# A change to a kernel

A Trainium2 kernel in Tile for eight cores. Each change is traced through the code before it is run; then its result is given, and at the end why.

## The inputs

From the reference program:

~~~python
D_MODEL = 1024
BATCH = 1
SEQ = 1024
DEPTH = 1
MIX_WIDTH = D_MODEL
RET_HEADS = 4
RET_DK = MIX_WIDTH // (2 * RET_HEADS)
RET_DV = MIX_WIDTH // (2 * RET_HEADS)
RET_WIDTH = RET_HEADS * RET_DV
RET_CHUNK = 128
DIFF_HEADS = 4
DIFF_DQK = MIX_WIDTH // (4 * DIFF_HEADS)
DIFF_DV = 2 * DIFF_DQK
DIFF_WIDTH = DIFF_HEADS * DIFF_DV
Q_BLOCK = 128
IN_SPLITS = [RET_HEADS * RET_DK, RET_HEADS * RET_DK, RET_WIDTH, RET_WIDTH,
             DIFF_HEADS * 2 * DIFF_DQK, DIFF_HEADS * 2 * DIFF_DQK, DIFF_WIDTH]
IN_COLS = sum(IN_SPLITS)
IN_OFFSETS = [int(o) for o in np.cumsum(IN_SPLITS)[:-1]]
PEER_HEADS = 8
PEER_TOPK = 16
N_KEYS = 128
N_EXPERTS = N_KEYS * N_KEYS
PEER_DQ = 256
PEER_TOKEN_BLOCK = 128
RMS_EPS = 1e-6
NEG_INF = -1e30
kernel_name = "hybrid_retnet_diffattn_peer"
_drawn_inputs = setup_float32
def setup_float32(seed: int = 0) -> dict:
    key = jax.random.key(0)
    ks = jax.random.split(key, 13)
    f = jnp.float32
    x = jax.random.normal(ks[0], (BATCH, SEQ, D_MODEL), f)
    norm_mix_g = 1.0 + 0.02 * jax.random.normal(ks[1], (DEPTH, D_MODEL), f)
    w_in = jax.random.normal(ks[2], (DEPTH, D_MODEL, IN_COLS), f) * D_MODEL ** -0.5
    diff_lambda = 0.1 * jax.random.normal(ks[3], (DEPTH, 4, DIFF_DQK), f)
    diff_subln_g = 1.0 + 0.02 * jax.random.normal(ks[4], (DEPTH, DIFF_DV), f)
    w_out = jax.random.normal(ks[5], (DEPTH, MIX_WIDTH, D_MODEL), f) * MIX_WIDTH ** -0.5
    norm_ffn_g = 1.0 + 0.02 * jax.random.normal(ks[6], (DEPTH, D_MODEL), f)
    peer_wq = jax.random.normal(ks[7], (DEPTH, D_MODEL, PEER_HEADS * PEER_DQ), f) * D_MODEL ** -0.5
    peer_subkeys = jax.random.normal(ks[8], (DEPTH, PEER_HEADS, 2, N_KEYS, PEER_DQ // 2), f) * (PEER_DQ // 2) ** -0.5
    peer_u = jax.random.normal(ks[9], (DEPTH, N_EXPERTS, D_MODEL), f) * D_MODEL ** -0.5
    peer_v = jax.random.normal(ks[10], (DEPTH, N_EXPERTS, D_MODEL), f) * PEER_TOPK ** -0.5
    final_norm_g = 1.0 + 0.02 * jax.random.normal(ks[11], (D_MODEL,), f)
    return {"x": x, "norm_mix_g": norm_mix_g, "w_in": w_in, "diff_lambda": diff_lambda,
            "diff_subln_g": diff_subln_g, "w_out": w_out, "norm_ffn_g": norm_ffn_g,
            "peer_wq": peer_wq, "peer_subkeys": peer_subkeys, "peer_u": peer_u,
            "peer_v": peer_v, "final_norm_g": final_norm_g}
def setup_float32(seed=0):
    import zlib
    import numpy as np
    out = dict(_drawn_inputs(seed))
    spreads = {}
    factors = {'diff_lambda': 7.069, 'diff_subln_g': 4.006, 'norm_ffn_g': 9.808, 'final_norm_g': 8.041}
    for name, (base, spread) in spreads.items():
        noise = np.random.default_rng([zlib.crc32(name.encode()), seed]).standard_normal(out[name].shape)
        drawn = base * np.exp(spread * noise) if base else spread * noise
        out[name] = __import__('jax').numpy.asarray(drawn.astype(out[name].dtype))
    for name, factor in factors.items():
        out[name] = (out[name] * factor).astype(out[name].dtype)
    return out
def setup_inputs():
    return {k: jnp.asarray(v).astype(jnp.bfloat16) for k, v in setup_float32(0).items()}
~~~

## The kernel

This version passes the check below. Parts that the changes do not touch are left out, as marked.

~~~python
from contextlib import ExitStack
import numpy as np
import ml_dtypes
import concourse.bass as bass
import concourse.tile as tile
from concourse import mybir
from concourse.replica_groups import get_hbm_peer
F32 = mybir.dt.float32
F16 = mybir.dt.float16
BF = mybir.dt.bfloat16
U16 = mybir.dt.uint16
OP = mybir.AluOpType
AF = mybir.ActivationFunctionType
AX = mybir.AxisListType
GROUPS = [list(range(8))]
SEG = [16 // (a + 1) for a in range(16)]
START = np.cumsum([0] + SEG)[:16]
NCAND = sum(SEG)
BIGNEG = -3.0e38
def input_shard_spec():
    return {}
def _tables():
# ... lines 23 to 53 left out
        idb=np.eye(128).astype(ml_dtypes.bfloat16),
# ... lines 55 to 57 left out
def kernel(tc, ins, outs):
# ... lines 59 to 62 left out
    ET = mybir.EngineType
# ... lines 64 to 66 left out
    V, S, G, T = nc.vector, nc.scalar, nc.gpsimd, nc.tensor
    K = 1024
    def xchg(dst, src, stream, rearrange=None, repeat=None):
        with tc.collective(replica_groups=GROUPS, shared_outs=[dst], sems=1, stream=stream) as cc:
            (recv,) = cc.sems
            inc = cc.remote_dma_broadcast_einops(dst, src, remote_sem=recv, rearrange=rearrange, repeat=repeat)
            cc.wait_inc(recv, inc, acquire=[dst])
    with ExitStack() as es:
        cst = es.enter_context(tc.sbuf_pool(name="cst", bufs=1))
        big = es.enter_context(tc.sbuf_pool(name="big", bufs=1))
        sm = es.enter_context(tc.sbuf_pool(name="sm", bufs=3))
        ph = ExitStack()
        pools = [ph.enter_context(tc.psum_pool(name="psA1", bufs=3)), ph.enter_context(tc.psum_pool(name="psB1", bufs=2))]
        def bt(shape, dt, off, name):
            return big.tile(shape, dt, offset=int(off), name=name)
        def pa(shape, dt, name):
            return pools[0].tile(shape, dt, name=name, tag="a")
        def pb(shape, dt, name):
            return pools[1].tile(shape, dt, name=name, tag="b")
        idf = cst.tile([128, 128], F16, name="idf")
        idb = cst.tile([128, 128], BF, name="idb")
        gmix = cst.tile([128, 8], BF, name="gmix")
        gffn = cst.tile([128, 8], BF, name="gffn")
        xt = [bt([128, 2, 1024], BF, (96 + 4 * q) * K, f"x{q}") for q in range(2)]
        xv = x[0].rearrange("(i e two r) d -> e two r i d", e=2, two=2, r=64)
        def load_x(hf):
            for e in range(2):
                nc.sync.dma_start(
                    out=xt[hf][64 * e:64 * e + 64, :, :],
                    in_=xv[e, bass.ds(spar, 1), :, 2 * hf:2 * hf + 2, :].rearrange("o r i d -> (o r) i d"))
        win = {s: bt([128, 8, 128], BF, (112 + 2 * z) * K, f"win{s}") for z, s in enumerate((1, 5, 0, 4))}
        wvg = bt([128, 8, 3, 128], BF, 120 * K, "wvg")
        wv = w_in[0].rearrange("(k p) (s h c) -> s p k h c", p=128, s=7, h=4)
        wdst = {s: win[s][:] for s in (1, 5, 0, 4)}
        for z, s in enumerate((2, 6, 3)):
            wdst[s] = wvg[:, :, z, :]
        def load_w(s):
            nc.sync.dma_start(out=wdst[s], in_=wv[s, :, :, bass.ds(shead, 1), :].rearrange("p k o c -> p k (o c)"))
        wrm = cst.tile([128, 1], F32, name="wrm")
        G.memset(wrm[:], 0.0)
        S.activation(out=wrm[:], in_=wrm[:], func=AF.Exp)
        nc.scalar.dma_start(out=idb[:], in_=tab["idb"][:, :])
        nc.scalar.dma_start(out=gmix[:], in_=ins["norm_mix_g"][0].rearrange("(k p) -> p k", p=128), allow_slow_non_contiguous=True)
        load_x(0)
        load_x(1)
# ... lines 112 to 114 left out
        ones = cst.tile([128, 128], F16, name="ones")
# ... lines 116 to 129 left out
        negh = cst.tile([128, 16], F32, name="negh")
        G.memset(negh[:], -0.5)
        vv = [bt([128, 4, 2, 130], F16, 138 * K + 2304 * u, f"vv{u}") for u in range(2)]
        G.memset(vv[0][:, :, :, 128:130], 1.0)
        nmw = [[bt([128, 128], F16, 183 * K + 1024 + 256 * (4 * z + i), f"nmw{z}{i}") for i in range(4)] for z in range(2)]
        for z in range(2):
            for i in range(4):
                G.memset(nmw[z][i][:], 0.0)
        for u in range(2):
            kpsrc = tab["kpos"][bass.ds(spid, 1), u, :, :].rearrange("o p j -> (o p) j")
            nc.sync.dma_start(out=kA[u][64:65, :], in_=kpsrc)
            nc.sync.dma_start(out=kB[u][0:1, :], in_=kpsrc)
        causal = bt([128, 2, 2, 128], BF, 128 * K, "causal")
        nc.sync.dma_start(out=causal[:], in_=tab["causal"][bass.ds(spid, 1), :, :, :, :].rearrange("o p z u j -> (o p) z u j"))
        dmask = bt([128, 2, 4, 128], F16, 126 * K, "dmask")
        nc.sync.dma_start(out=dmask[:], in_=tab["dmask"][bass.ds(spid, 1), :, :, :, :].rearrange("o p u d m -> (o p) u d m"))
        dl = cst.tile([128, 4, 64], BF, name="dl")
        nc.sync.dma_start(out=dl[:], in_=ins["diff_lambda"][0:1, :, :].to_broadcast([128, 4, 64]))
        gsub = cst.tile([128, 128], BF, name="gsub")
        nc.sync.dma_start(out=gsub[:], in_=ins["diff_subln_g"][0:1, :].to_broadcast([128, 128]))
        nc.sync.dma_start(out=gffn[:], in_=ins["norm_ffn_g"][0].rearrange("(k p) -> p k", p=128), allow_slow_non_contiguous=True)
        gmf = cst.tile([128, 8], F32, name="gmf")
        V.tensor_copy(out=gmf[:], in_=gmix[:])
        def pow_rstd(dst, n):
            G.tensor_tensor(out=dst, in0=dst, in1=negh[0:n, 0:dst.shape[1]], op=OP.pow)
        ss4 = cst.tile([128, 4], F32, name="ss4")
        rs4 = cst.tile([128, 4], F32, name="rs4")
        rs4h = cst.tile([128, 4], F32, name="rs4h")
        xT = bt([128, 8, 512], F16, 145 * K, "xT")
        rB = bt([128, 512], F32, 165 * K, "rB")
        def xpose(hf):
            ps = pa([128, 8, 2, 128], BF, f"pt{hf}")
            for j in range(2):
                for kt in range(8):
                    T.transpose(ps[:, kt, j, :], xt[hf][:, j, kt * 128:(kt + 1) * 128], idb[:])
            for kt in range(8):
                dst = xT[:, kt, hf * 256:(hf + 1) * 256].rearrange("p (j m) -> p j m", j=2)
                if kt % 8 not in (1, 4, 6):
                    V.tensor_scalar(out=dst, in0=ps[:, kt, :, :], scalar1=gmf[:, kt:kt + 1], scalar2=None, op0=OP.mult)
                else:
                    S.activation(out=dst, in_=ps[:, kt, :, :], func=AF.Copy, scale=gmf[:, kt:kt + 1])
        def norm_sq(js):
            for j in js:
                src = xt[j // 2][:, j % 2, :]
                junk = bt([128, 1024], BF, (167 + 2 * (j % 2)) * K, f"junk{j}")
                if j % 2:
                    S.activation(out=junk[:], in_=src, func=AF.Square, accum_out=ss4[:, j:j + 1])
                else:
                    V.scalar_tensor_tensor(out=junk[:], in0=src, scalar=1.0, in1=src, op0=OP.mult, op1=OP.mult, accum_out=ss4[:, j:j + 1])
        def norms():
            V.tensor_scalar(out=rs4[:], in0=ss4[:], scalar1=1.0 / 1024, scalar2=1e-6, op0=OP.mult, op1=OP.add)
            pow_rstd(rs4[:], 128)
            V.tensor_scalar(out=rs4h[:], in0=rs4[:], scalar1=0.5, scalar2=None, op0=OP.mult)
            pr = pb([128, 4, 128], F32, "prB")
            for j in range(4):
                dg = sm.tile([128, 128], F16, name="dg", bufs=2)
                V.tensor_scalar(out=dg[:], in0=idf[:], scalar1=rs4[:, j:j + 1], scalar2=None, op0=OP.mult)
                T.matmul(pr[:, j, :], ones[:], dg[:], start=True, stop=True)
            S.activation(out=rB[:], in_=pr[:].rearrange("p j m -> p (j m)"), func=AF.Copy)
        kr = [bt([128, 512], F16, (135 + u) * K, f"kr{u}") for u in range(2)]
        qr = bt([128, 512], F16, 137 * K, "qr")
        sil = bt([128, 4, 128], F32, 143 * K, "sil")
        def proj(s):
            ps = pb([128, 512], F32, "pp")
            for kt in range(8):
                T.matmul(ps[:], win[s][:, kt, :], xT[:, kt, :], start=kt == 0, stop=kt == 7)
            if s == 1:
                V.tensor_tensor(out=kr[0][:], in0=ps[:], in1=rB[:], op=OP.mult)
            elif s == 0:
                V.tensor_tensor(out=qr[:], in0=ps[:], in1=rB[:], op=OP.mult)
            elif s == 5:
                V.tensor_tensor(out=kA[0][0:64, :], in0=ps[0:64, :], in1=rB[0:64, :], op=OP.mult)
                return V.tensor_tensor(out=kB[0][64:128, :], in0=ps[64:128, :], in1=rB[64:128, :], op=OP.mult)
            else:
                V.scalar_tensor_tensor(out=qA[0:64, :], in0=ps[0:64, :], scalar=0.125, in1=rB[0:64, :], op0=OP.mult, op1=OP.mult)
                V.scalar_tensor_tensor(out=qB[64:128, :], in0=ps[64:128, :], scalar=0.125, in1=rB[64:128, :], op0=OP.mult, op1=OP.mult)
        def proj_vg(b):
            ps = pb([128, 384], F32, "pp")
            for kt in range(8):
                T.matmul(ps[:], xT[:, kt, b * 128:(b + 1) * 128], wvg[:, kt, :, :].rearrange("p s c -> p (s c)"), start=kt == 0, stop=kt == 7)
            vlast = S.activation(out=vv[0][:, b, :, 0:128], in_=ps[:, 0:256].rearrange("p (s c) -> p s c", s=2), func=AF.Copy, scale=rs4[:, b:b + 1])
            th = sm.tile([128, 128], F32, name="th", bufs=2)
            rg = sm.tile([128, 128], F32, name="rg", bufs=2)
            S.activation(out=th[:], in_=ps[:, 256:384], func=AF.Tanh, scale=rs4h[:, b:b + 1])
            V.tensor_scalar(out=rg[:], in0=ps[:, 256:384], scalar1=rs4[:, b:b + 1], scalar2=None, op0=OP.mult)
            V.scalar_tensor_tensor(out=sil[:, b, :], in0=th[:], scalar=1.0, in1=rg[:], op0=OP.add, op1=OP.mult)
            return vlast
        ysend = bt([128, 8, 2, 64], F16, 161 * K, "ysend")
        yrecv = bt([128, 2, 8, 64], F16, 163 * K, "yrecv")
        nlam = cst.tile([128, 1], F32, name="nlam")
        gsf = cst.tile([128, 128], F32, name="gsf")
        PT, smk = {}, {}
        halves = ((qA, kA, 96), (qB, kB, 32))
        def blk(i):
            return slice(i * 128, (i + 1) * 128)
        psS = {}
        def att_s(i, z):
            n = i + 1
            q_, k_, row = halves[z]
            ps = psS[i, z] = pa([128, 2, 512], F32, "psS")
            for u in range(2):
                if i:
                    T.matmul(ps[:, u, 0:i * 128], q_[:, blk(i)], k_[u][:, 0:i * 128], start=True, stop=True)
                T.matmul(ps[:, u, blk(i)], q_[:, blk(i)], k_[u][:, blk(i)], start=True, stop=False)
                T.matmul(ps[:, u, blk(i)], idb[:], causal[:, 0, u, :], start=False, stop=True)
            with nc.allow_low_precision("row max rounded to fp16"):
                V.tensor_reduce(out=nmw[z][i][:, row:row + 1], in_=ps[:, :, 0:n * 128], axis=AX.XY, op=OP.max, negate=True)
        def att_p(i, z):
            q_, k_, row = halves[z]
            pn = psS[i, z][:, 0, 0:128]
            T.matmul(pn, nmw[z][i][:], idf[:], start=True, stop=True)
            S.activation(out=q_[row:row + 1, blk(i)], in_=psS[i, z][row:row + 1, 0, 0:128], func=AF.Copy)
        def att_t(i, z):
            n = i + 1
            q_, k_, row = halves[z]
            ps = pa([128, 2, 4, 128], F32, "psT")
            for u in range(2):
                for kb in range(n):
                    T.matmul(ps[:, u, kb, :], k_[u][:, blk(kb)], q_[:, blk(i)], start=True, stop=kb != i)
                    if kb == i:
                        T.matmul(ps[:, u, kb, :], idb[:], causal[:, 1, u, :], start=False, stop=True)
            PT[i, z] = bt([128, 2, 4, 128], F16, (96 + 4 * i + 2 * z) * K, f"PT{i}{z}")
            S.activation(out=PT[i, z][:, :, 0:n, :], in_=ps[:, :, 0:n, :], func=AF.Exp)
        def att_r(i):
            n = i + 1
            smk[i] = bt([128, 2, 4, 128], F16, (145, 147, 167, 169)[i] * K, f"smk{i}")
            ps = pa([128, 2, 4, 128], F32, "pr")
            for u in range(2):
                for kb in range(n):
                    T.matmul(ps[:, u, kb, :], kr[u][:, blk(kb)], qr[:, blk(i)], start=True, stop=True)
            V.tensor_tensor(out=smk[i][:, :, 0:n, :], in0=ps[:, :, 0:n, :], in1=dmask[:, :, 3 - i:4, :], op=OP.mult)
        po = {}
        def att_av(i):
            if i % 2:
                t = pa([128, 2, 512], F32, "po")
                po[i], po[i - 1] = t[:, 0, 0:390].rearrange("p (z d) -> p z d", z=3), t[:, 1, 0:390].rearrange("p (z d) -> p z d", z=3)
            kbs = [(u, kb) for u in range(2) for kb in range(i + 1)]
            for z in range(3):
                w = 128 if z == 0 else 129
                for t, (u, kb) in enumerate(kbs):
                    lhs = smk[i] if z == 0 else PT[i, z - 1]
                    T.matmul(po[i][:, z, 0:w], lhs[:, u, kb, :], vv[u][:, kb, min(z, 1), 0:w], start=t == 0, stop=t == len(kbs) - 1)
        def att_norm(g):
            ss = sm.tile([128, 2, 2], F32, name="ssy", bufs=2)
            rs = sm.tile([128, 4], F32, name="rsy", bufs=2)
            rs3 = rs[:].rearrange("p (z j) -> p z j", z=2)
            dys = []
            for j in range(2):
                i = 2 * g + j
                jk = sm.tile([128, 128], F16, name="jk", bufs=2)
                S.activation(out=jk[:], in_=po[i][:, 0, 0:128], func=AF.Square, accum_out=ss[:, 0, j:j + 1])
                rz = sm.tile([128, 2], F32, name="rz")
                V.reciprocal(out=rz[:].unsqueeze(2), in_=po[i][:, 1:3, 128:129])
                V.tensor_tensor(out=rz[:, 1:2], in0=rz[:, 1:2], in1=nlam[:], op=OP.mult)
                dy = sm.tile([128, 128], F32, name="dy", bufs=4)
                V.tensor_scalar(out=dy[:], in0=po[i][:, 1, 0:128], scalar1=rz[:, 0:1], scalar2=None, op0=OP.mult)
                V.scalar_tensor_tensor(out=dy[:], in0=po[i][:, 2, 0:128], scalar=rz[:, 1:2], in1=dy[:], op0=OP.mult, op1=OP.add)
                jk2 = sm.tile([128, 128], F16, name="jk", bufs=2)
                S.activation(out=jk2[:], in_=dy[:], func=AF.Square, accum_out=ss[:, 1, j:j + 1])
                dys.append(dy)
            V.tensor_scalar(out=rs3[:, 0, :], in0=ss[:, 0, :], scalar1=4.0 / 128, scalar2=4e-6, op0=OP.mult, op1=OP.add)
            V.tensor_scalar(out=rs3[:, 1, :], in0=ss[:, 1, :], scalar1=1.0 / 128, scalar2=1e-6, op0=OP.mult, op1=OP.add)
            pow_rstd(rs[:], 128)
            yy = sm.tile([128, 2, 2, 128], F16, name="yy", bufs=2)
            for j in range(2):
                i = 2 * g + j
                V.scalar_tensor_tensor(out=yy[:, 0, j, :], in0=po[i][:, 0, 0:128], scalar=rs3[:, 0, j:j + 1], in1=sil[:, i, :], op0=OP.mult, op1=OP.mult)
                V.scalar_tensor_tensor(out=yy[:, 1, j, :], in0=dys[j][:], scalar=rs3[:, 1, j:j + 1], in1=gsf[:], op0=OP.mult, op1=OP.mult)
            return yy
        def att_yT(g, yy):
            pty = pb([128, 2, 2, 128], F16, "pty")
            for k in range(2):
                for j in range(2):
                    T.transpose(pty[:, k, j, :], yy[:, k, j, :], idf[:])
            V.tensor_copy(out=ysend[:, 4 * g:4 * g + 4, :, :].rearrange("p (j s) k m -> p k j s m", j=2), in_=pty[:].rearrange("p k j (s m) -> p k j s m", s=2))
        uT = [bt([128, 8, 128], BF, 2 * K * (e + 4), f"uT{e}") for e in range(16)]
        uview = ins["peer_u"][0]
        un = {}
        def load_u(e1):
            un[e1] = bt([128, 1024], BF, ((155, 157, 159, 171, 173, 175, 177, 179, 181)[e1 % 9]) * K, f"un{e1}")
            return nc.sync.dma_start(out=un[e1][:], in_=uview[bass.ds(spid * 2048 + e1 * 128, 128), :])
        def upose(e1):
            pt = pb([128, 8, 128], BF, "pu")
            for kt in range(8):
                T.transpose(pt[:, kt, :], un[e1][:, kt * 128:(kt + 1) * 128], idb[:])
            if e1 % 2:
                S.activation(out=uT[e1][:], in_=pt[:], func=AF.Copy)
            else:
                V.tensor_copy(out=uT[e1][:], in_=pt[:])
        lp = bt([128, 2, 64], F32, 183 * K, "lp")
        lsum = sm.tile([128, 2], F32, name="lsum")
        lex = sm.tile([128, 2], F32, name="lex")
        dl4 = dl[:].rearrange("p (a b) d -> p a b d", b=2)
        V.tensor_tensor(out=lp[:], in0=dl4[:, :, 0, :], in1=dl4[:, :, 1, :], op=OP.mult)
        V.tensor_reduce(out=lsum[:], in_=lp[:], axis=AX.X, op=OP.add)
        S.activation(out=lex[:], in_=lsum[:], func=AF.Exp)
        V.scalar_tensor_tensor(out=nlam[:], in0=lex[:, 1:2], scalar=-0.2, in1=lex[:, 0:1], op0=OP.add, op1=OP.subtract)
        V.tensor_scalar(out=gsf[:], in0=gsub[:], scalar1=0.8, scalar2=None, op0=OP.mult)
        gfp = cst.tile([128, 128], BF, name="gfp")
        g8 = cst.tile([8, 128], BF, name="g8")
        rep8 = cst.tile([8, 128], BF, name="rep8")
        blk8 = cst.tile([128, 128], F32, name="blk8")
        gff = cst.tile([128, 8], F32, name="gff")
        V.tensor_copy(out=gff[:], in_=gffn[:])
        norm_sq((1,))
        xpose(0)
        norm_sq((0, 3))
        xpose(1)
        norm_sq((2,))
        norms()
        ups = iter(range(16))
        def up(k=1):
            for _ in range(k):
                upose(next(ups))
        def after(inst, dep):
            tc.add_manual_dep(inst.ins, dep.ins.name, mybir.DependencyInfo(mybir.DependencyClass.Sync, mybir.DependencyReason.DATA), reason="bulk loads follow the key/value exchange")
        remote = [(kr[1][:], kr[0][:]), (kA[1][0:64, :], kA[0][0:64, :]), (kB[1][64:128, :], kB[0][64:128, :]), (vv[1][:], vv[0][:])]
        with tc.manual_schedule(engines={ET.PE, ET.SP}):
            wo = bt([128, 8, 1024], BF, 72 * K, "wo")
            wov = w_out[0].rearrange("(k p) d -> p k d", p=128)
            skn = bt([128, 16, 128], BF, 88 * K, "skn")
            skT = bt([128, 16, 128], BF, 92 * K, "skT")
            wqs = bt([128, 8, 2048], BF, 40 * K, "wqs")
            def load_q(kt):
                nc.sync.dma_start(out=wqs[:, kt, :], in_=wq[0, kt * 128:(kt + 1) * 128, :])
            def load_wo(q):
                return nc.sync.dma_start(out=wo[:, 2 * q:2 * q + 2, :], in_=wov[:, 2 * q:2 * q + 2, :])
            proj(1)
            kdone = proj(5)
            after(load_u(0), kdone)
            for e1 in range(1, 9):
                load_u(e1)
            load_wo(0)
            load_wo(1)
            U = [(3, 0), (3, 1), (2, 0), (2, 1), (1, 0), (1, 1), (0, 0), (0, 1)]
            with tc.collective(replica_groups=GROUPS, shared_outs=[d for d, _ in remote], sems=4, stream="kv") as cc:
                for arm in tc.SwitchCoreId([ET.Pool], n=128):
                    peer = get_hbm_peer(arm.pa)
                    for (d, s_), sem in zip(remote[:3], cc.sems):
                        cc.remote_dma(d, s_, remote_sem=sem, pid=peer.peer_pid, routing_id=peer.peer_routing_id, dma_engine_mask=peer.peer_dma_mask)
# ... lines 370 to 381 left out
                vdone = proj_vg(3)
                for arm in tc.SwitchCoreId([ET.Pool], n=128):
                    peer = get_hbm_peer(arm.pa)
                    cc.remote_dma(vv[1][:], vv[0][:], remote_sem=cc.sems[3], pid=peer.peer_pid, routing_id=peer.peer_routing_id, dma_engine_mask=peer.peer_dma_mask)
                cc.wait_inc(cc.sems[3], 16, acquire=[vv[1][:]])
            after(load_wo(2), vdone)
            load_wo(3)
# ... lines 389 to 397 left out
            att_t(*U[1])
            up()
            att_s(*U[4])
            att_p(*U[3])
            att_t(*U[2])
            att_r(3)
            up()
            load_u(9)
            load_u(10)
# ... lines 407 to 409 left out
            att_t(*U[3])
            up()
            att_s(*U[6])
            att_p(*U[5])
            att_t(*U[4])
            att_r(2)
            up()
            load_u(11)
            load_u(12)
# ... lines 419 to 454 left out
        vt = [bt([128, 1024], BF, 2 * K * e, f"v{e}") for e in range(16)]
        def load_v(e1):
            nc.sync.dma_start(out=vt[e1][:], in_=ins["peer_v"][0][bass.ds(spid * 2048 + e1 * 128, 128), :])
        for e1 in range(4):
            load_v(e1)
        def skpose():
            for q in range(2):
                pt = pb([128, 8, 128], BF, "pu")
                for kt in range(8):
                    T.transpose(pt[:, kt, :], skn[:, q * 8 + kt, :], idb[:])
                V.tensor_copy(out=skT[:, q * 8:q * 8 + 8, :], in_=pt[:])
        with tc.manual_schedule(engines={ET.PE}):
# ... lines 467 to 469 left out
            sx = sm.tile([128, 2], F32, name="sx", bufs=1)
# ... lines 471 to 481 left out
            rx = sm.tile([128, 1], F32, name="rx", bufs=1)
# ... lines 483 to 485 left out
            dgx = sm.tile([128, 128], F16, name="dg", bufs=2)
            V.tensor_scalar(out=dgx[:], in0=idf[:], scalar1=rx[:], scalar2=None, op0=OP.mult)
            xnT = cst.tile([128, 8, 128], F16, name="xnT")
# ... lines 489 to 498 left out
            def q_mm(g):
                ps = pb([128, 4, 128], F32, "pq")
                for j in range(4):
                    hs = g * 4 + j
                    for kt in range(8):
                        T.matmul(ps[:, j, :], wqs[:, kt, hs * 128:(hs + 1) * 128], xnT[:, kt, :], start=kt == 0, stop=kt == 7)
                V.tensor_copy(out=qT[:, g * 4:g * 4 + 4, :], in_=ps[:])
            def s_mm(g):
                ps2 = pb([128, 4, 128], F32, "pq")
                for j in range(4):
                    hs = g * 4 + j
                    T.matmul(ps2[:, j, :], qT[:, hs, :], skT[:, hs, :], start=True, stop=True)
                S.activation(out=Sc[:, g * 4:g * 4 + 4, :], in_=ps2[:], func=AF.Copy)
# ... lines 512 to 528 left out
            idxs = cst.tile([128, 16, 16], U16, name="idxs")
            cand = bt([128, 8, NCAND], F32, 181 * K, "cand")
            ctop = cst.tile([128, 8, 16], F32, name="ctop")
            cpos = cst.tile([128, 8, 16], U16, name="cpos")
            W3 = cst.tile([128, 3, 8, 16], F16, name="W3")
            WT = cst.tile([128, 3, 128], F16, name="WT")
            def topk():
                for hs in range(16):
                    S2 = sm.tile([128, 128], F32, name="S2", bufs=2)
# ... lines 538 to 542 left out
                idf16 = sm.tile([128, 16, 16], F16, name="idf16", bufs=1)
# ... lines 544 to 554 left out
                for h in range(8):
                    c2 = sm.tile([128, NCAND], F32, name="c2", bufs=2)
# ... lines 557 to 561 left out
                ce = sm.tile([128, 8, 16], F32, name="ce", bufs=1)
                V.tensor_tensor(out=ce[:], in0=ctop[:], in1=ctop[:, :, 0:1].to_broadcast([128, 8, 16]), op=OP.subtract)
                S.activation(out=ce[:], in_=ce[:], func=AF.Exp)
                csum = sm.tile([128, 8], F32, name="csum", bufs=1)
                V.tensor_reduce(out=csum[:], in_=ce[:], axis=AX.X, op=OP.add)
                crec = sm.tile([128, 8], F32, name="crec", bufs=1)
                V.reciprocal(out=crec[:], in_=csum[:])
                V.tensor_tensor(out=W3[:, 0, :, :], in0=ce[:], in1=crec[:].unsqueeze(2).to_broadcast([128, 8, 16]), op=OP.mult)
                pf = sm.tile([128, 8, 16], F16, name="pf", bufs=1)
                V.tensor_copy(out=pf[:], in_=cpos[:])
                d1 = sm.tile([128, 8, 15], F16, name="d1", bufs=1)
# ... lines 573 to 578 left out
                bsum = sm.tile([128, 8, 16], F16, name="bsum", bufs=1)
                isum = sm.tile([128, 8, 16], F16, name="isum", bufs=1)
                def b4(ap, n):
                    return ap.unsqueeze(1).to_broadcast([128, 8, n, 16])
                with nc.allow_low_precision("small exact integers"):
                    V.tensor_tensor(out=ge[:, :, 0:15, :], in0=pf[:].unsqueeze(2).to_broadcast([128, 8, 15, 16]), in1=b4(startx, 15), op=OP.is_ge)
                    V.tensor_tensor(out=tmp[:, :, 0:15, :], in0=ge[:, :, 0:15, :], in1=b4(dstartx, 15), op=OP.mult)
                    V.tensor_reduce(out=bsum[:], in_=tmp[:, :, 0:15, :].rearrange("p h a k -> p h k a"), axis=AX.X, op=OP.add)
                    V.tensor_tensor(out=bsum[:], in0=pf[:], in1=bsum[:], op=OP.subtract)
                    V.tensor_tensor(out=tmp[:, :, 0:15, :], in0=ge[:, :, 0:15, :], in1=d1[:].unsqueeze(3).to_broadcast([128, 8, 15, 16]), op=OP.mult)
                    V.tensor_reduce(out=isum[:], in_=tmp[:, :, 0:15, :].rearrange("p h a k -> p h k a"), axis=AX.X, op=OP.add)
                    V.tensor_tensor(out=W3[:, 1, :, :], in0=isum[:], in1=ih[:, :, 0, 0:1].to_broadcast([128, 8, 16]), op=OP.add)
                    V.tensor_tensor(out=ge[:], in0=bsum[:].unsqueeze(2).to_broadcast([128, 8, 16, 16]), in1=b4(iota16, 16), op=OP.is_equal)
                    V.tensor_tensor(out=tmp[:], in0=ge[:], in1=ih[:, :, 1, :].unsqueeze(3).to_broadcast([128, 8, 16, 16]), op=OP.mult)
                    V.tensor_reduce(out=W3[:, 2, :, :], in_=tmp[:].rearrange("p h a k -> p h k a"), axis=AX.X, op=OP.add)
            def wpose():
                ptw = pb([128, 3, 128], F16, "ptw")
                for q in range(3):
                    T.transpose(ptw[:, q, :], W3[:, q, :, :].rearrange("p h k -> p (h k)"), idf[:])
                V.tensor_copy(out=WT[:], in_=ptw[:])
            act = bt([128, 8, 16, 128], F16, 112 * K, "act")
            def u_mm(e1):
                for hf in range(2):
                    ps = pb([128, 512], F32, "pact")
                    for kt in range(8):
                        T.matmul(ps[:], uT[e1][:, kt, :], xall[:, :, kt, hf * 64:(hf + 1) * 64], start=kt == 0, stop=kt == 7)
                    S.activation(
                        out=act[:, 4 * hf:4 * hf + 4, e1, :].rearrange("p i (r t) -> p i r t", t=16),
                        in_=ps[:].rearrange("p (r i t) -> p i r t", r=8, i=4), func=AF.Gelu)
                if e1 + 4 < 16:
                    load_v(e1 + 4)
            gdst = [bt([128, 8, 16, 16], F16, (40 + 4 * i) * K, f"gdst{i}") for i in range(8)]
            orecv = [bt([128, 8, 8, 16], F16, (144 + 2 * i) * K, f"orecv{i}") for i in range(8)]
            frecv = [bt([128, 8, 128], BF, (160 + 2 * i) * K, f"frecv{i}") for i in range(8)]
            oh = [[bt([128, 128, 16], F16, (72 + 8 * j + 4 * q) * K, f"oh{q}{j}") for j in range(2)] for q in range(2)]
            oview = out[0].rearrange("(r i a) (k c) -> i (a k) r c", r=8, i=8, c=128)
            gs, cc_ = {}, [None]
            def g_mm(i):
                tsl = slice(16 * i, 16 * i + 16)
                def bc(q):
                    return WT[:, q, tsl].unsqueeze(1).to_broadcast([128, 128, 16])
                A, B = oh[0][i % 2], oh[1][i % 2]
                V.tensor_tensor(out=A[:], in0=iotax[:], in1=bc(1), op=OP.is_equal)
# ... lines 622 to 625 left out
                for tq in range(4):
                    pg = pb([128, 4, 128], F32, "pg")
                    for tt in range(4):
                        T.matmul(pg[:, tt, :], B[:, :, tq * 4 + tt], A[:, :, tq * 4 + tt], start=True, stop=True)
                    S.activation(out=gsv[:, :, tq * 4:tq * 4 + 4], in_=pg[:].rearrange("p t e -> p e t"), func=AF.Copy)
                cc = cc_[0]
                inc = cc.remote_dma_broadcast_einops(gdst[i][:], gs[i][:], remote_sem=cc.sems[i], rearrange="R p S e t -> S p R e t")
                cc.wait_inc(cc.sems[i], inc, acquire=[gdst[i][:]])
            def v_mm(i):
                for eh in range(2):
                    av = act[:, i, eh * 8:eh * 8 + 8, :].rearrange("p e (r t) -> p e r t", t=16)
                    V.tensor_tensor(out=av, in0=av, in1=gdst[i][:, :, eh * 8:eh * 8 + 8, :].rearrange("p r e t -> p e r t"), op=OP.mult)
                os_ = bt([128, 8, 8, 16], F16, (96 + 2 * (i % 2)) * K, f"os{i}")
                for db in range(8):
                    if db % 4 == 0:
                        po = pa([128, 4, 128], F32, "pv")
                    for e1 in range(16):
                        T.matmul(po[:, db % 4, :], vt[e1][:, db * 128:(db + 1) * 128], act[:, i, e1, :], start=e1 == 0, stop=e1 == 15)
                    if db % 4 == 3:
                        for q in range(2):
                            src = po[:, 2 * q:2 * q + 2, :].rearrange("p k (s t) -> p k s t", t=16)
                            dst = os_[:, :, db - 3 + 2 * q:db - 1 + 2 * q, :].rearrange("p s k t -> p k s t")
                            if q:
                                V.tensor_copy(out=dst, in_=src)
                            else:
                                S.activation(out=dst, in_=src, func=AF.Copy)
                    if db == 5 and i:
                        r_sum(i - 1)
                cc = cc_[0]
                inc = cc.remote_dma_broadcast_einops(orecv[i][:], os_[:], remote_sem=cc.sems[8 + i], rearrange="R p S k t -> S p R k t")
                cc.wait_inc(cc.sems[8 + i], inc, acquire=[orecv[i][:]])
            fin = {}
            def r_sum(i):
                o = (100 + 4 * (i % 3)) * K
                a1 = bt([128, 4, 128], F16, o, f"a1_{i}")
                a2 = bt([128, 2, 128], F16, o + 1024, f"a2_{i}")
                ft = bt([128, 16, 8], F16, o + 1536, f"ft{i}")
                fg = bt([128, 8, 16], F32, o + 2048, f"fg{i}")
                rv = orecv[i][:].rearrange("p r k t -> p r (k t)")
                V.tensor_tensor(out=a1[:], in0=rv[:, 0:4, :], in1=rv[:, 4:8, :], op=OP.add)
                V.tensor_tensor(out=a2[:], in0=a1[:, 0:2, :], in1=a1[:, 2:4, :], op=OP.add)
                V.tensor_tensor(out=fg[:], in0=a2[:, 0, :].rearrange("p (k t) -> p k t", t=16), in1=x2T[:, :, 16 * i:16 * i + 16], op=OP.add)
                V.tensor_tensor(out=ft[:].rearrange("p t k -> p k t"), in0=a2[:, 1, :].rearrange("p (k t) -> p k t", t=16), in1=fg[:], op=OP.add)
                pft = pb([128, 128], F16, "pft")
                T.transpose(pft[:], ft[:].rearrange("p t k -> p (t k)"), idf[:])
                sf = sm.tile([128, 1], F32, name="sf", bufs=2)
                jf = bt([128, 128], F16, o + 2560, f"jf{i}")
                S.activation(out=jf[:], in_=pft[:], func=AF.Square, accum_out=sf[:])
                fin[i] = (pft, sf)
            def r_out(i):
                o = (100 + 4 * (i % 3)) * K
                pft, sf = fin[i]
                pss = pb([128, 1], F32, "pss")
                T.matmul(pss[:], blk8[:], sf[:], start=True, stop=True)
                rf = sm.tile([128, 1], F32, name="rf", bufs=2)
                V.tensor_scalar(out=rf[:], in0=pss[:], scalar1=1.0 / 1024, scalar2=1e-6, op0=OP.mult, op1=OP.add)
                pow_rstd(rf[:], 128)
                fo = bt([128, 128], BF, o + 3072, f"fo{i}")
                V.scalar_tensor_tensor(out=fo[:], in0=pft[:], scalar=rf[:], in1=gfp[:], op0=OP.mult, op1=OP.mult)
                cc = cc_[0]
# ... lines 686 to 690 left out
            topk()
            for e1 in range(1, 11):
                u_mm(e1)
            wpose()
            u_mm(11)
            outs_ = [t[:] for t in gdst + orecv + frecv]
            with tc.collective(replica_groups=GROUPS, shared_outs=outs_, sems=24, stream="m") as cc:
                cc_[0] = cc
                for e1 in range(12, 16):
                    u_mm(e1)
                    g_mm(e1 - 12)
                for i in range(8):
                    v_mm(i)
# ... lines 704 to 710 left out
~~~

## The check

Each version is built for the chip and then run in the instruction-level simulator with its race detector on. The run must end, and the outputs must be finite and agree with the reference within bounds. A version can fail by a data race, a semaphore race, a deadlock, NaN or inf, wrong values, a read of memory that it has not written, or a refusal by the build. The simulator fills memory that was never written with NaN and refuses most reads of bytes that still belong to an earlier tile. Tile gives a tile its slot at its first write; tiles of one tag take their slots in the order in which the code first writes them, while other ready work may be reordered; a deadlock over slots is found when the kernel is built.

## Change 1, to the kernel above

~~~diff
--- before.py
+++ after.py
@@ -157,17 +157,25 @@
         rs4h = cst.tile([128, 4], F32, name="rs4h")
         xT = bt([128, 8, 512], F16, 145 * K, "xT")
         rB = bt([128, 512], F32, 165 * K, "rB")
+        wz = bt([128, 512], BF, 155 * K, "wz")
+        V.memset(wz[:], 0.0)
+        def warm(n):
+            ps = pa([128, 512], F32, "warm")
+            for _ in range(n):
+                T.matmul(ps[:], wz[:, 0:128], wz[:], start=True, stop=True)
         def xpose(hf):
-            ps = pa([128, 8, 2, 128], BF, f"pt{hf}")
-            for j in range(2):
-                for kt in range(8):
-                    T.transpose(ps[:, kt, j, :], xt[hf][:, j, kt * 128:(kt + 1) * 128], idb[:])
-            for kt in range(8):
-                dst = xT[:, kt, hf * 256:(hf + 1) * 256].rearrange("p (j m) -> p j m", j=2)
-                if kt % 8 not in (1, 4, 6):
-                    V.tensor_scalar(out=dst, in0=ps[:, kt, :, :], scalar1=gmf[:, kt:kt + 1], scalar2=None, op0=OP.mult)
+            for z in range(2):
+                ps = (pb if hf == 0 else pa)([128, 4, 2, 128], BF, f"pt{hf}{z}")
+                for k in range(4):
+                    for j in range(2):
+                        kt = 4 * z + k
+                        T.transpose(ps[:, k, j, :], xt[hf][:, j, kt * 128:(kt + 1) * 128], idb[:])
+                cols = slice(hf * 256, (hf + 1) * 256)
+                if z == 0:
+                    V.tensor_tensor(out=xT[:, 0:4, cols], in0=ps[:].rearrange("p k j m -> p k (j m)"), in1=gmf[:, 0:4].unsqueeze(2).to_broadcast([128, 4, 256]), op=OP.mult)
                 else:
-                    S.activation(out=dst, in_=ps[:, kt, :, :], func=AF.Copy, scale=gmf[:, kt:kt + 1])
+                    for k in range(4):
+                        S.activation(out=xT[:, 4 + k, cols], in_=ps[:, k, :, :].rearrange("p j m -> p (j m)"), func=AF.Copy, scale=gmf[:, 4 + k:5 + k])
         def norm_sq(js):
             for j in js:
                 src = xt[j // 2][:, j % 2, :]
@@ -180,6 +188,7 @@
             V.tensor_scalar(out=rs4[:], in0=ss4[:], scalar1=1.0 / 1024, scalar2=1e-6, op0=OP.mult, op1=OP.add)
             pow_rstd(rs4[:], 128)
             V.tensor_scalar(out=rs4h[:], in0=rs4[:], scalar1=0.5, scalar2=None, op0=OP.mult)
+        def norm_rows():
             pr = pb([128, 4, 128], F32, "prB")
             for j in range(4):
                 dg = sm.tile([128, 128], F16, name="dg", bufs=2)
@@ -193,6 +202,8 @@
             ps = pb([128, 512], F32, "pp")
             for kt in range(8):
                 T.matmul(ps[:], win[s][:, kt, :], xT[:, kt, :], start=kt == 0, stop=kt == 7)
+            if s == 1:
+                norm_rows()
             if s == 1:
                 V.tensor_tensor(out=kr[0][:], in0=ps[:], in1=rB[:], op=OP.mult)
             elif s == 0:
@@ -259,42 +270,44 @@
                     T.matmul(ps[:, u, kb, :], kr[u][:, blk(kb)], qr[:, blk(i)], start=True, stop=True)
             V.tensor_tensor(out=smk[i][:, :, 0:n, :], in0=ps[:, :, 0:n, :], in1=dmask[:, :, 3 - i:4, :], op=OP.mult)
         po = {}
+        pos = {}
         def att_av(i):
-            if i % 2:
-                t = pa([128, 2, 512], F32, "po")
-                po[i], po[i - 1] = t[:, 0, 0:390].rearrange("p (z d) -> p z d", z=3), t[:, 1, 0:390].rearrange("p (z d) -> p z d", z=3)
+            po = pa([128, 3, 130], F32, "po")
             kbs = [(u, kb) for u in range(2) for kb in range(i + 1)]
             for z in range(3):
                 w = 128 if z == 0 else 129
                 for t, (u, kb) in enumerate(kbs):
                     lhs = smk[i] if z == 0 else PT[i, z - 1]
-                    T.matmul(po[i][:, z, 0:w], lhs[:, u, kb, :], vv[u][:, kb, min(z, 1), 0:w], start=t == 0, stop=t == len(kbs) - 1)
+                    T.matmul(po[:, z, 0:w], lhs[:, u, kb, :], vv[u][:, kb, min(z, 1), 0:w], start=t == 0, stop=t == len(kbs) - 1)
+            pos[i] = bt([128, 3, 130], F32, (112 + 2 * i) * K, f"pos{i}")
+            if i % 2:
+                S.activation(out=pos[i][:, :, 0:129], in_=po[:, :, 0:129], func=AF.Copy)
+            else:
+                V.tensor_copy(out=pos[i][:, :, 0:129], in_=po[:, :, 0:129])
         def att_norm(g):
             ss = sm.tile([128, 2, 2], F32, name="ssy", bufs=2)
             rs = sm.tile([128, 4], F32, name="rsy", bufs=2)
             rs3 = rs[:].rearrange("p (z j) -> p z j", z=2)
-            dys = []
-            for j in range(2):
+            for j in (1, 0):
                 i = 2 * g + j
                 jk = sm.tile([128, 128], F16, name="jk", bufs=2)
-                S.activation(out=jk[:], in_=po[i][:, 0, 0:128], func=AF.Square, accum_out=ss[:, 0, j:j + 1])
-                rz = sm.tile([128, 2], F32, name="rz")
-                V.reciprocal(out=rz[:].unsqueeze(2), in_=po[i][:, 1:3, 128:129])
+                S.activation(out=jk[:], in_=pos[i][:, 0, 0:128], func=AF.Square, accum_out=ss[:, 0, j:j + 1])
+                rz = sm.tile([128, 2], F32, name="rz", bufs=4)
+                V.reciprocal(out=rz[:].unsqueeze(2), in_=pos[i][:, 1:3, 128:129])
                 V.tensor_tensor(out=rz[:, 1:2], in0=rz[:, 1:2], in1=nlam[:], op=OP.mult)
-                dy = sm.tile([128, 128], F32, name="dy", bufs=4)
-                V.tensor_scalar(out=dy[:], in0=po[i][:, 1, 0:128], scalar1=rz[:, 0:1], scalar2=None, op0=OP.mult)
-                V.scalar_tensor_tensor(out=dy[:], in0=po[i][:, 2, 0:128], scalar=rz[:, 1:2], in1=dy[:], op0=OP.mult, op1=OP.add)
+                dy = pos[i][:, 1, 0:128]
+                V.tensor_scalar(out=dy, in0=dy, scalar1=rz[:, 0:1], scalar2=None, op0=OP.mult)
+                V.scalar_tensor_tensor(out=dy, in0=pos[i][:, 2, 0:128], scalar=rz[:, 1:2], in1=dy, op0=OP.mult, op1=OP.add)
                 jk2 = sm.tile([128, 128], F16, name="jk", bufs=2)
-                S.activation(out=jk2[:], in_=dy[:], func=AF.Square, accum_out=ss[:, 1, j:j + 1])
-                dys.append(dy)
+                S.activation(out=jk2[:], in_=dy, func=AF.Square, accum_out=ss[:, 1, j:j + 1])
             V.tensor_scalar(out=rs3[:, 0, :], in0=ss[:, 0, :], scalar1=4.0 / 128, scalar2=4e-6, op0=OP.mult, op1=OP.add)
             V.tensor_scalar(out=rs3[:, 1, :], in0=ss[:, 1, :], scalar1=1.0 / 128, scalar2=1e-6, op0=OP.mult, op1=OP.add)
             pow_rstd(rs[:], 128)
             yy = sm.tile([128, 2, 2, 128], F16, name="yy", bufs=2)
             for j in range(2):
                 i = 2 * g + j
-                V.scalar_tensor_tensor(out=yy[:, 0, j, :], in0=po[i][:, 0, 0:128], scalar=rs3[:, 0, j:j + 1], in1=sil[:, i, :], op0=OP.mult, op1=OP.mult)
-                V.scalar_tensor_tensor(out=yy[:, 1, j, :], in0=dys[j][:], scalar=rs3[:, 1, j:j + 1], in1=gsf[:], op0=OP.mult, op1=OP.mult)
+                V.scalar_tensor_tensor(out=yy[:, 0, j, :], in0=pos[i][:, 0, 0:128], scalar=rs3[:, 0, j:j + 1], in1=sil[:, i, :], op0=OP.mult, op1=OP.mult)
+                V.scalar_tensor_tensor(out=yy[:, 1, j, :], in0=pos[i][:, 1, 0:128], scalar=rs3[:, 1, j:j + 1], in1=gsf[:], op0=OP.mult, op1=OP.mult)
             return yy
         def att_yT(g, yy):
             pty = pb([128, 2, 2, 128], F16, "pty")
@@ -308,14 +321,23 @@
         def load_u(e1):
             un[e1] = bt([128, 1024], BF, ((155, 157, 159, 171, 173, 175, 177, 179, 181)[e1 % 9]) * K, f"un{e1}")
             return nc.sync.dma_start(out=un[e1][:], in_=uview[bass.ds(spid * 2048 + e1 * 128, 128), :])
-        def upose(e1):
+        def upose(e1, eng=None):
             pt = pb([128, 8, 128], BF, "pu")
             for kt in range(8):
                 T.transpose(pt[:, kt, :], un[e1][:, kt * 128:(kt + 1) * 128], idb[:])
-            if e1 % 2:
+            eng = eng or ("a" if e1 % 2 else "v")
+            if eng == "a":
                 S.activation(out=uT[e1][:], in_=pt[:], func=AF.Copy)
             else:
                 V.tensor_copy(out=uT[e1][:], in_=pt[:])
+        with tc.manual_schedule(engines={ET.PE}):
+            warm(9)
+            norm_sq((0, 1))
+            xpose(0)
+            xpose(1)
+            norm_sq((2, 3))
+            norms()
+            warm(12)
         lp = bt([128, 2, 64], F32, 183 * K, "lp")
         lsum = sm.tile([128, 2], F32, name="lsum")
         lex = sm.tile([128, 2], F32, name="lex")
@@ -331,16 +353,10 @@
         blk8 = cst.tile([128, 128], F32, name="blk8")
         gff = cst.tile([128, 8], F32, name="gff")
         V.tensor_copy(out=gff[:], in_=gffn[:])
-        norm_sq((1,))
-        xpose(0)
-        norm_sq((0, 3))
-        xpose(1)
-        norm_sq((2,))
-        norms()
         ups = iter(range(16))
-        def up(k=1):
+        def up(k=1, eng=None):
             for _ in range(k):
-                upose(next(ups))
+                upose(next(ups), eng)
         def after(inst, dep):
             tc.add_manual_dep(inst.ins, dep.ins.name, mybir.DependencyInfo(mybir.DependencyClass.Sync, mybir.DependencyReason.DATA), reason="bulk loads follow the key/value exchange")
         remote = [(kr[1][:], kr[0][:]), (kA[1][0:64, :], kA[0][0:64, :]), (kB[1][64:128, :], kB[0][64:128, :]), (vv[1][:], vv[0][:])]
@@ -637,18 +653,17 @@
                     V.tensor_tensor(out=av, in0=av, in1=gdst[i][:, :, eh * 8:eh * 8 + 8, :].rearrange("p r e t -> p e r t"), op=OP.mult)
                 os_ = bt([128, 8, 8, 16], F16, (96 + 2 * (i % 2)) * K, f"os{i}")
                 for db in range(8):
-                    if db % 4 == 0:
-                        po = pa([128, 4, 128], F32, "pv")
+                    if db % 2 == 0:
+                        po = pa([128, 2, 128], F32, "pv")
                     for e1 in range(16):
-                        T.matmul(po[:, db % 4, :], vt[e1][:, db * 128:(db + 1) * 128], act[:, i, e1, :], start=e1 == 0, stop=e1 == 15)
-                    if db % 4 == 3:
-                        for q in range(2):
-                            src = po[:, 2 * q:2 * q + 2, :].rearrange("p k (s t) -> p k s t", t=16)
-                            dst = os_[:, :, db - 3 + 2 * q:db - 1 + 2 * q, :].rearrange("p s k t -> p k s t")
-                            if q:
-                                V.tensor_copy(out=dst, in_=src)
-                            else:
-                                S.activation(out=dst, in_=src, func=AF.Copy)
+                        T.matmul(po[:, db % 2, :], vt[e1][:, db * 128:(db + 1) * 128], act[:, i, e1, :], start=e1 == 0, stop=e1 == 15)
+                    if db % 2:
+                        src = po[:].rearrange("p k (s t) -> p k s t", t=16)
+                        dst = os_[:, :, db - 1:db + 1, :].rearrange("p s k t -> p k s t")
+                        if db % 4 == 3:
+                            V.tensor_copy(out=dst, in_=src)
+                        else:
+                            S.activation(out=dst, in_=src, func=AF.Copy)
                     if db == 5 and i:
                         r_sum(i - 1)
                 cc = cc_[0]
~~~

### Trace

1. Hunks, in order.
 - Hunk 1: new `wz` (155K, BF, 1 KiB) and `warm(n)` on tag "a". `xpose` is split into two half tiles `pt{hf}{z}`, tag "b" for hf 0 and tag "a" for hf 1, with one Vector multiply or four Scalar copies each.
 - Hunk 2: the `prB`/`dg`/`rB` part of `norms` becomes `norm_rows`.
 - Hunk 3: `proj(1)` calls `norm_rows` after its matmuls.
 - Hunk 4: `att_av` takes one "a" tile `[128, 3, 130]` per block and copies it to SBUF `pos[i]` at (112 + 2i)K. `att_norm` reads `pos`, runs j as (1, 0), works on `dy` in place, and gives `rz` 4 bufs.
 - Hunk 5: `upose` takes `eng`. A manual PE block holds `warm(9)`, the norms, the transposes and `warm(12)`.
 - Hunk 6: the old calls are removed; `up` takes `eng`.
 - Hunk 7: `v_mm` uses `[128, 2, 128]` tiles, each evacuated by one copy.

2. `wz` spans 155K to 156K. Its neighbours are `xT` (145K to 153K) and `ysend` (161K). `un0` at 155K to 157K is the one printed overlap. Could the load of `un0` land under `warm(12)`? The reads of `wz` are PE matmuls issued before `proj(1)`. `after(load_u(0), kdone)` makes the load wait for a Vector op that consumes `proj(5)`, whose matmuls come later on PE. The Trainium skill says that matmuls complete in program order, so the warm reads are over. `V.memset(wz[:], 0.0)` writes all 512 columns first.

3. PSUM slots. Tag "a" has 3 slots of 4 KiB and tag "b" has 2 of 2 KiB, which makes 8 banks. First writes on "a" are `warm(9)` slot 0, `pt10` slot 1, `pt11` slot 2, then `warm(12)` slot 0 again, whose earlier tile has only PE writes. On "b": `pt00` slot 0, `pt01` slot 1, `pp` of `proj(1)` slot 0 after the Vector multiply has read it, `prB` slot 1 after four Scalar copies. `prB` and `pp` are live together, exactly two slots.
 Is there a cycle? The `prB` matmuls need `dg`, which needs `rs4` and `idf`. None of these needs `pp` evacuated. `rB` follows, then `kr[0]` frees `pp`. The chain runs forward only.

4. `xpose` values. `ps` is `[128, 4, 2, 128]` BF, 2048 bytes, one bank; the transposes write whole 128-element runs starting on 256-byte boundaries, so every pair is an aligned word. For z = 0, `in0` is `[128, 4, 256]` from PSUM and `in1` is a broadcast of `gmf[:, 0:4]` in SBUF, so there is one PSUM tensor input. Destination columns hf·256 + j·128 + m match the old ones. For z = 1, `xT[:, 4 + k, cols]` uses `gmf[:, 4 + k:5 + k]`. All 8 kt are covered for both hf.

5. Norms. `norm_sq((0, 1))` and `norm_sq((2, 3))` fill all four columns of `ss4` before `norms` reads them. `junk0`/`junk2` share 167K and `junk1`/`junk3` share 169K, each pair on one engine. `rB` is written inside `proj(1)` before the multiply by `rB` there, and later projections find it written. `idf` is loaded in lines that are left out.

6. `att_av` at i = 3. `po` is 3·130·4 = 1560 bytes, inside one bank. `kbs` has 8 entries. The matmuls write `po[:, z, 0:w]` with `w = 128 if z == 0 else 129`:
 - z = 0: flat elements 0 to 127.
 - z = 1: 130 to 258.
 - z = 2: 260 to 388.
 Elements 128, 129, 259 and 389 are written by nothing. The groups are sequential with disjoint columns, so each group's start does not disturb finished data.

7. The copy that follows is `S.activation(out=pos[i][:, :, 0:129], in_=po[:, :, 0:129], func=AF.Copy)` for odd i, and `V.tensor_copy` over the same range for even i. It reads elements 0 to 128, 130 to 258 and 260 to 388. Is element 128 (z = 0, column 128) ever written in this tile? Step 6 says no: the z = 0 matmul stops at 127 and z = 1 starts at 130. No memset of `po` exists. The old code read `po[i][:, 0, 0:128]` for z = 0 and column 128 only through `po[i][:, 1:3, 128:129]`, so it never touched this element.

8. What do those bytes hold? Element 128 is bytes 512 to 515 of a tag "a" slot. Earlier occupants were full-size tiles: `psS` for i = 3 writes `ps[:, 0, 0:384]` and block 3, and `psT` and `pr` for n = 4 also write column 128 of the first bank. So the slot carries an earlier tile's value there. The check refuses most reads of bytes that still belong to an earlier tile; if a slot had never been written there, the bytes would be NaN. Nothing later uses `pos[i][:, 0, 128]`, so the number itself would be harmless, but the read takes place on all 128 partitions. It happens for i = 3, 2, 1 and 0 alike, whatever the schedule.

9. `pos` placement: 112K, 114K, 116K and 118K, 1560 bytes each, over `win[1]`, `win[5]`, `win[0]` and `win[4]`. Those are read by projections that feed attention, so they are dead by then. `PT` ends at 112K. `act` (112K to 144K) also covers `sil`, which `att_norm` reads last along with `pos`, and it is written only in `u_mm`. Lines 419 to 454 are left out, so any other tenant there stays open.

10. `att_norm`. `pos[i]` for both i of a group must precede it; the order of calls is partly left out. In place, `dy` is read and written elementwise at the same addresses, and z = 2 is a separate range. Column 128 of z = 1 and 2 is written, so `rz` is finite. `yy` reads `pos[i][:, 1, 0:128]` after both updates.

11. `v_mm`: db 0/1, 2/3, 4/5, 6/7 each take a 1 KiB tile. At db = 1 and 5 Scalar copies, at 3 and 7 Vector copies, to `os_[:, :, db - 1:db + 1, :]`, covering columns 0 to 7 once. `r_sum(i - 1)` at db = 5 uses tag "b" only. `eng` defaults to None, which keeps the old parity choice.

12. Weighing. The start-up changes, the moved row norm and `v_mm` close. The one fault found is the evacuation in `att_av`, which takes column 128 of z = 0 from a PSUM tile that never wrote it. It occurs on every schedule, at the first evacuated block. The forecast is a refused read of stale PSUM bytes; the remaining doubt is whether the check sees a single unused column.

Verdict before the run: it reads memory that it has not written, or goes out of bounds (chance of passing: 14 in 100).

### Result

The version read memory that it had not written, or went out of bounds.

~~~text
concourse.bass_interp.WorkerFailure: Worker process crashed during simulation: 1 (exit code 1), 7 (exit code 1), 8 (exit code 1)
Worker 1 raised RuntimeError: Attempt to read data for psum tensor po_1272 (id: 43) accessed memory that's potentially conflicting with
- pr_1224 (line 83, id: 38)
(The other workers' errors are in this exception's `raised`, and on stderr.)
~~~

## Trying a fix

Steps 7 and 8 found this: `po_1272` (id 43) is the tile evacuated in `att_av`, and `pr_1224` (line 83, id 38) is the `att_r` tile whose bytes column 128 of z = 0 still holds. A repair can write that column; `vv` already has it, so width 129 suffices.

~~~diff
--- before.py
+++ after.py
@@ -276,5 +276,5 @@
             kbs = [(u, kb) for u in range(2) for kb in range(i + 1)]
             for z in range(3):
-                w = 128 if z == 0 else 129
+                w = 129
                 for t, (u, kb) in enumerate(kbs):
                     lhs = smk[i] if z == 0 else PT[i, z - 1]
~~~

With `w = 129`, z = 0 writes elements 0 to 128, exactly what both evacuation copies read, and stays clear of z = 1 at 130. The extra operand column is defined: the memset covers 128:130 for both middle indices of `vv[0]`, and `vv[1]` receives all of `vv[0]`. The sum is finite and unused, and the bank is unchanged. What remains is a later fault the crash hid, chiefly a left-out tenant over `pos` at 112K to 120K. Chance of passing: 86 in 100.

The patched version passed the check.

The run confirms that writing column 128 of z = 0 removes the refusal, and no second fault showed; the left-out tenant over `pos` that the forecast named as a risk gave none. The patched version was not run on a chip. The patch cures the fault and adds no order. It adds only one unused output column to each z = 0 matmul. Copying z = 0 at `0:128` separately should also mend it (not run).

## Why change 1 failed

The rule that decides the case comes from the check: most reads of bytes that still belong to an earlier tile are refused, this copy's among them, whether or not the value is used later. Before the change no such read took place, because `att_norm` read `po` directly, z = 0 at `0:128` and column 128 only through `1:3`.

On a chip only a stale value would be copied. `att_norm` reads z = 0 at `0:128` and column 128 only through `1:3`, so the printed code never uses it, and only the checker objects (not run).

The trace in hindsight. The forecast was right. Steps 6 to 8 decided it.

False steps:
- Step 2, "the one printed overlap": `un9` (9 % 9 = 0) also sits at 155K, and `orecv5` spans 154K to 156K.
- Step 8, "Earlier occupants were full-size tiles": `warm`, `pt10` and `pt11` take 2 KiB of a 4 KiB slot. `pr`, which the message names, is full size.
- Step 9, "also covers `sil`": `sil` spans 143K to 145K, so `act` reaches only its first KiB. "written only in `u_mm`": `v_mm` also writes `act`, through `out=av`.

Steps 5, 9 and 10 left points to omitted lines. The result settles step 12's doubt: one unused column is enough. The patched version keeps every other change.

To carry over. When direct reads of a PSUM tile are replaced by one bulk copy to SBUF, compare the copied range with the columns each matmul group writes: a padding column that nothing wrote in this tile is then read too, and the read is refused where the bytes still belong to an earlier tile, even if the copy is never used.
